# A change to a kernel

A Trainium2 kernel in Tile. Each change is traced through the code before it is run; then its result is given, and at the end why.

## The inputs

From the reference program:

~~~python
D_MODEL = 1024
BATCH = 1
SEQ = 512
DEPTH = 1
DEC_BATCH = 1
DEC_SEQ = 2048
PAST_LEN = 128
HEAD_DIM = 64
N_Q_HEADS = 8
N_KV_HEADS = 2
GQA_GROUP = N_Q_HEADS // N_KV_HEADS
D_ATTN = N_Q_HEADS * HEAD_DIM
D_KV = N_KV_HEADS * HEAD_DIM
WINDOW = 128
BLOCK = 128
POOL_WINDOWS = (2, 4, 8, 16)
N_POOL_GROUPS = len(POOL_WINDOWS)
D_POOL = 256
POOL_GROUP_DIM = D_POOL // N_POOL_GROUPS
D_HYENA = 256
HYENA_ORDER = 2
FILTER_BANDS = 16
FILTER_EMB = 1 + 2 * FILTER_BANDS
FILTER_HIDDEN = 64
N_FILTERS = 2 * HYENA_ORDER
DECAY_FAST_PCT = 0.3
DECAY_SLOW_PCT = 1.5
DECAY_TARGET = 1e-2
SHORT_CONV = 3
D_IN_PROJ = D_ATTN + 2 * D_KV + D_POOL + (HYENA_ORDER + 1) * D_HYENA
D_CAT = D_ATTN + D_POOL + D_HYENA
D_FF = 2816
FFN_CONV = 3
EPS = 1e-6
NEG_INF = -1e30
kernel_name = "hymba_style_bidir_hybrid_encoder"
~~~

The reference program's inputs, by name, type and shape:

~~~text
x_prompt: float32 [1, 512, 1024]
x_sample: float32 [1, 2048, 1024]
norm1_g: float32 [1, 1024]
w_in: float32 [1, 1024, 1792]
q_norm_g: float32 [1, 64]
k_norm_g: float32 [1, 64]
attn_sink: float32 [1, 8]
pool_w: float32 [1, 4, 64, 64]
pool_scale: float32 [1, 256]
hy_conv_w: float32 [1, 3, 768]
hy_conv_b: float32 [1, 768]
filt_w1: float32 [1, 33, 64]
filt_b1: float32 [1, 64]
filt_freq1: float32 [1, 64]
filt_w2: float32 [1, 64, 64]
filt_b2: float32 [1, 64]
filt_freq2: float32 [1, 64]
filt_w3: float32 [1, 64, 1024]
hy_bias: float32 [1, 2, 256]
out_norm_g: float32 [1, 1024]
w_out: float32 [1, 1024, 1024]
norm2_g: float32 [1, 1024]
w_ffn_in: float32 [1, 1024, 5632]
ffn_conv_w: float32 [1, 3, 5632]
ffn_conv_b: float32 [1, 5632]
w_ffn_out: float32 [1, 2816, 1024]
~~~

## The kernel

This version passes the check below. Parts that the changes do not touch are left out, as marked.

~~~python
from contextlib import ExitStack
import itertools
import math
import numpy as np
import concourse.bass as bass
import concourse.tile as tile
from concourse import mybir
from concourse._compat import with_exitstack
F32 = mybir.dt.float32
F32R = mybir.dt.float32r
AF = mybir.ActivationFunctionType
ALU = mybir.AluOpType
PSUM = bass.MemoryType.PSUM
DRAM = bass.MemoryType.DRAM
DM = 1024
KD = DM // 128
# ... lines 17 to 19 left out
EPS = 1e-6
# ... lines 21 to 29 left out
        self.L = L
# ... lines 31 to 36 left out
        self.NB = L // 128
SEQS = {"s": Seq("s", 2048), "p": Seq("p", 512)}
# ... lines 39 to 44 left out
    k1 = np.arange(32, dtype=f8)
# ... lines 46 to 55 left out
    for nm, qs in (("s1a", (0, 2)), ("s1b", (1, 3))):
# ... lines 57 to 71 left out
    for nm, qs in (("i1a", (0, 2)), ("i1b", (1, 3))):
# ... lines 73 to 92 left out
        L, N2, J, R, G, Cp = s.L, s.N2, s.J, s.R, s.G, s.Cp
# ... lines 94 to 165 left out
def _arrays(inputs):
# ... lines 167 to 170 left out
    p = {k: t[k] for k, _ in CONST + MCONST if k in t}
    p["go"], p["fcb"] = cols(x["out_norm_g"][0]), cols(x["ffn_conv_b"][0])
# ... lines 173 to 179 left out
    for h in range(2):
        r = slice(64 * h, 64 * h + 64)
        p["w1"][33 * h:33 * h + 33, r] = x["filt_w1"][0]
        p["w2"][r, r] = x["filt_w2"][0]
    for g in range(4):
        r = slice(64 * (g % 2), 64 * (g % 2) + 64)
        p["poolw"][r, g // 2 * 128 + r.start:g // 2 * 128 + r.stop] = x["pool_w"][0, g]
    p["hyb"][0] = x["hy_bias"][0].reshape(-1)
    two = [np.stack([x[k][0] for k in ks], 1) for ks in (("filt_freq1", "filt_b1", "filt_freq2", "filt_b2"), ("q_norm_g", "k_norm_g", "q_norm_g"))]
    p["fb"], p["qk"] = (np.concatenate([v, v], 0) for v in two)
    p["sink"] = np.broadcast_to(x["attn_sink"][0], (128, 8))
    out = {k: x[k] for k in DIRECT}
    for nm, lay in (("cst", CONST), ("mcst", MCONST)):
        out[nm] = np.ascontiguousarray(np.concatenate([p[k].reshape(128, n) for k, n in lay], 1))
    out.update({k: t[k] for k in TABLES})
    return out
RATIO = 1.2
# ... lines 197 to 204 stand in the diff
class Trunk:
    def __init__(self, ctx, tc, d):
        self.ctx, self.tc, self.nc, self.d = ctx, tc, tc.nc, d
        self.dr = ctx.enter_context(tc.tile_pool(name="dr", bufs=1, space=DRAM, reuse_waits="tile"))
        self.qkv, self.pT, self.kd, self.cat, self.x2, self.act = {}, {}, {}, {}, {}, {}
        for s in SEQS.values():
            n = s.name
            self.qkv[n] = self.dr.tile([s.L, 768], F32, name="qkv" + n)
            self.pT[n] = self.dr.tile([DM, s.L], F32, name="pT" + n)
            self.kd[n] = self.dr.tile([2, 128, 32, s.Cp], F32, name="kd" + n)
            self.cat[n] = self.dr.tile([DM, s.L], F32, name="cat" + n)
            self.x2[n] = self.dr.tile([s.L, DM], F32, name="x2" + n)
            self.act[n] = self.dr.tile([D_FF, s.L], F32, name="act" + n)
    def consts(self, c):
        nc, d = self.nc, self.d
        t = c.tile([128, sum(n for _, n in CONST)], F32, name="cst")
        def ident_load():
            nc.scalar.dma_start(out=t[:, :128], in_=d["cst"][:, :128])
            nc.scalar.dma_start(out=t[:, 128:], in_=d["cst"][:, 128:])
        self.ident_load = ident_load
        self.views(t, CONST)
        self.fcw = self.fcw.rearrange("p (i k) -> p i k", i=3)
        self.mhalf = c.tile([128, 8], F32, name="mhalf")
        nc.vector.memset(self.mhalf, -0.5)
        self.one = c.tile([128, 1], F32, name="one")
        nc.vector.memset(self.one, 1.0)
# ... lines 231 to 248 left out
    def bank(self, i):
        return self.ps.tile([128, 512], F32, tag=f"b{i}", name=f"b{i}")
    def rotate(self, ids):
        it = itertools.cycle(ids)
        return lambda: self.bank(next(it))
    def need(self, key):
        while key not in self.done:
            yield None
    def until(self, t):
        while self.now < t:
            yield None
# ... lines 260 to 262 left out
    def split(self, x, hi, lo):
        nc = self.nc
        self.keep(nc.scalar.activation(hi, x, AF.Copy))
        self.keep(nc.vector.tensor_tensor(lo, x, hi, op=ALU.subtract))
    def mm3(self, ps, lhi, llo, rhi, rlo, start, stop):
        nc = self.nc
        nc.tensor.matmul(ps, lhsT=lhi, rhs=rhi, start=start, stop=False)
        nc.tensor.matmul(ps, lhsT=lhi, rhs=rlo, start=False, stop=False)
        nc.tensor.matmul(ps, lhsT=llo, rhs=rhi, start=False, stop=stop)
    def row(self, pool, src, name):
        t = pool.tile([128, DM], F32, bufs=1, name=name)
        self.nc.sync.dma_start(out=t, in_=src.rearrange("(o f) -> o f", o=1).to_broadcast([128, DM]))
        return t
    def norm_load(self, pool, src, n, bufs):
        x = pool.tile([128, DM], F32, tag="nx", bufs=bufs, name="nx")
        self.nc.sync.dma_start(out=x[:n], in_=src)
        return x
    def norm(self, pool, g, x, n):
        nc = self.nc
        sq = pool.tile([128, DM], F32, tag="nsq", bufs=1, name="nsq")
        ss = pool.tile([128, 1], F32, tag="ss", bufs=3, name="ss")
        self.keep(nc.scalar.activation(sq[:n], x[:n], AF.Square, accum_out=ss[:n]))
        self.keep(nc.vector.tensor_scalar(ss[:n], ss[:n], 1.0 / DM, EPS, op0=ALU.mult, op1=ALU.add))
        r = pool.tile([128, 1], F32, tag="rr", bufs=3, name="rr")
        self.keep(nc.gpsimd.tensor_tensor(r[:n], ss[:n], self.mhalf[:n, 0:1], op=ALU.pow))
        self.keep(nc.vector.scalar_tensor_tensor(x[:n], x[:n], r[:n], g[:n], op0=ALU.mult, op1=ALU.mult))
        return x
    def norm_t(self, xn, n, hi, lo, c0, bank):
        nc = self.nc
        for k0 in range(0, KD, 4):
            ps = bank()
            for i in range(4):
                k = k0 + i
                nc.tensor.transpose(ps[:, i * 128:i * 128 + n], xn[:n, 128 * k:128 * k + 128], self.ident[:n, :n])
            pv = ps.rearrange("p (k t) -> p k t", k=4)[:, :, :n]
# ... lines 298 to 445 stand in the diff
        q = pool.tile([128, 512], F32, tag="q", bufs=1, name="q")
        nc.vector.tensor_scalar(q, x, 1.0 / TWO_PI, MAGIC, op0=ALU.mult, op1=ALU.add)
        nc.vector.tensor_scalar(q, q, MAGIC, None, op0=ALU.subtract)
        for cc in (PI_C1, PI_C2, PI_C3):
            nc.vector.scalar_tensor_tensor(x, q, -cc, x, op0=ALU.mult, op1=ALU.add)
        nc.vector.tensor_scalar(x, x, PI_LIM, -PI_LIM, op0=ALU.min, op1=ALU.max)
    def spectra(self, s, a):
        nc, tc, d = self.nc, self.tc, self.d
        J, G, n = s.J, s.G, s.name
        if "fb" not in self.done:
            self.done.add("fb")
            tc.keep_in_program_order(nc.vector.tensor_tensor(self.fb[:, :, 1], self.fb[:, :, 1], self.fb[:, :, 0], op=ALU.mult))
        with tc.tile_pool(name="spec" + n, bufs=2, side="right", reuse_waits="tile") as pool:
# ... lines 459 to 461 left out
            def first(i):
# ... lines 463 to 482 left out
            for i in range(s.L // 512 + 1):
                nxt = None
                if i < s.L // 512:
                    nxt = first(i)
# ... lines 487 to 544 left out
    def hyena(self, s, jobs, a):
# ... lines 546 to 548 left out
        n, L, R, G, J = s.name, s.L, s.R, s.G, s.J
        C = 128 * len(jobs[0]) // G
# ... lines 551 to 553 left out
        with tc.tile_pool(name="hy" + n, bufs=2, side="right", reuse_waits="tile") as pool:
# ... lines 555 to 603 left out
                    kb = pool.tile([128, nb, C], F32, tag="kb", name="kb")
# ... lines 605 to 714 left out
        n, L = s.name, s.L
# ... lines 716 to 736 left out
                def add(o, x, y):
                    nc.vector.tensor_tensor(o, x, y, op=ALU.add)
# ... lines 739 to 762 left out
        sq = pool.tile([128, 8, 64], F32, tag="sq", bufs=1, name="sq")
        nc.scalar.activation(sq[:, :nh], x, AF.Square)
        ss = pool.tile([128, 8], F32, tag="hss", bufs=2, name="hss")
# ... lines 766 to 770 left out
    def attention(self, s, qb, tb, ob_):
        nc, tc, d = self.nc, self.tc, self.d
        n, L, NB = s.name, s.L, s.NB
        qkv = self.qkv[n].rearrange("(b p) f -> p b f", p=128)
# ... lines 775 to 780 left out
        with tc.tile_pool(name="at" + n, bufs=2, side="right", reuse_waits="tile") as pool:
# ... lines 782 to 849 left out
            def scores(kv, blk, b, ctx):
# ... lines 851 to 854 left out
                k0, k1 = max(0, blk - 1), min(NB, blk + 2)
                nk = (k1 - k0) * 128
# ... lines 857 to 872 left out
                ng = pool.tile([128, 4], F32, tag="ng", name="ng")
                nc.vector.tensor_scalar(ng, mx, -1.0, None, op0=ALU.mult)
                es = pool.tile([128, 4], F32, tag="es", name="es")
                nc.vector.tensor_tensor(es, sk, mx, op=ALU.subtract)
                nc.scalar.activation(es, es, AF.Exp)
                den = pool.tile([128, 4], F32, tag="den", name="den")
                for h in range(4):
                    nc.scalar.activation(sc[h][:, :nk], sc[h][:, :nk], AF.Exp, bias=ng[:, h:h + 1],
                                         accum_out=den[:, h:h + 1])
                nc.vector.tensor_tensor(den, den, es, op=ALU.add)
                nc.vector.reciprocal(den, den)
                for h in range(4):
                    if h < 2:
                        nc.scalar.activation(sc[h][:, :nk], sc[h][:, :nk], AF.Copy, scale=den[:, h:h + 1])
                    else:
                        nc.vector.tensor_scalar(sc[h][:, :nk], sc[h][:, :nk], den[:, h:h + 1], None, op0=ALU.mult)
                for i in range(k1 - k0):
                    todo.append((kv, blk, sc, vv[:, k0 + i - w0, :], i, k1 - k0, self.now + T_SM))
            def product(po, phi, plo, v, i, nkb, kv, blk):
                nc.tensor.matmul(po, lhsT=v, rhs=phi, start=(i == 0), stop=False)
                nc.tensor.matmul(po, lhsT=v, rhs=plo, start=False, stop=(i == nkb - 1))
                if i == nkb - 1:
                    ob = pool.tile([64, 512], F32, tag="ob", name="ob")
                    nc.scalar.activation(ob, po[64:128], AF.Copy)
                    nc.vector.tensor_tensor(ob, po[0:64], ob, op=ALU.add)
# ... lines 898 to 903 stand in the diff
                    yield from self.until(t)
                    ps = tb()
                    for h in range(4):
                        nc.tensor.transpose(ps[:, h * 128:h * 128 + 128], sc[h][:, i * 128:i * 128 + 128], self.ident)
                    phi = pool.tile([128, 512], F32R, tag="phi", name="phi")
                    plo = pool.tile([128, 512], F32R, tag="plo", name="plo")
                    nc.scalar.activation(phi, ps, AF.Copy)
                    nc.vector.tensor_tensor(plo, ps, phi, op=ALU.subtract)
                    if open_:
                        t, args = open_.pop()
                        yield 430
                        yield from self.until(t)
# ... lines 916 to 918 left out
                    open_.append((self.now + T_PT, (self.po, phi, plo, v, i, nkb, kv, blk)))
                    yield 430
            todo, open_ = [], []
            units = [(kv, c, half) for c in range(nch) for kv in range(2) for half in range(2)]
            ctx = yield from prep(*units[0])
            for u, (kv, c, half) in enumerate(units):
                box = []
                def ahead():
                    box.append((yield from prep(*units[u + 1])))
                nxt = ahead() if u + 1 < len(units) else iter(())
                for b in range(2):
                    for cost in itertools.chain(scores(kv, 4 * c + 2 * half + b, b, ctx), outputs(6)):
                        yield cost
                        c2 = next(nxt, None)
                        if c2:
                            yield c2
                yield from nxt
                if box:
# ... lines 937 to 1021 stand in the diff
        with self.tc.tile_pool(name=f"ffp{n}{h0}", bufs=2, side=side, reuse_waits="tile") as pool:
            g2 = self.row(pool, self.d["norm2_g"][0], "g2")
            t, last = h0, None
            while t < h1 or last:
# ... lines 1026 to 1032 stand in the diff
                    yield from self.until(last[1])
                    self.norm_t(*last[0])
                    yield 900
                last = nxt
    def ffn_in(self, s, pool, cvp, hs, h0, t0, T, cuts, bank):
        nc, d = self.nc, self.d
        n, L = s.name, s.L
        hi, lo = hs
        for f in range(NF):
            cvs = []
            for part in range(2):
                m = part * NF + f
                w = pool.tile([128, KD, 128], F32, tag="fw", bufs=2, name="fw")
                nc.sync.dma_start(out=w, in_=d["w_ffn_in"][0, :, m * 128:m * 128 + 128].rearrange("(k p) f -> p k f", p=128))
                whi = pool.tile([128, KD, 128], F32R, tag="fwhi", bufs=3, name="fwhi")
                wlo = pool.tile([128, KD, 128], F32R, tag="fwlo", bufs=3, name="fwlo")
                self.split(w, whi, wlo)
                cv = cvp.tile([128, 1024], F32, tag="cv", bufs=3, name="cv")[:, :T]
                for a, b, c0, c1 in cuts:
                    ps = bank()
                    for k in range(KD):
                        self.mm3(ps[:, :c1 - c0], whi[:, k], wlo[:, k], hi[:, k, c0 - h0:c1 - h0], lo[:, k, c0 - h0:c1 - h0],
                                 k == 0, k == KD - 1)
                        if k < KD - 1:
                            yield 650 * (c1 - c0) / 512
                    nc.scalar.activation(cv[:, a - t0:b - t0], ps[:, a - c0:b - c0], AF.Identity, scale=self.fcw[:, 1, m:m + 1],
                                         bias=self.fcb[:, m:m + 1])
                    for tap in (0, 2):
                        x, y = max(a, 1 - tap), min(b, L + 1 - tap)
                        o = cv[:, x - t0:y - t0]
                        nc.vector.scalar_tensor_tensor(o, ps[:, x + tap - 1 - c0:y + tap - 1 - c0], self.fcw[:, tap, m:m + 1], o,
# ... lines 1064 to 1070 left out
    def wo_load(self, dst, f, raw):
        for h in range(2):
            hs = slice(h * 512, h * 512 + 512)
# ... lines 1074 to 1076 left out
        self.wo[f] = (dst[:, 0], dst[:, 1])
    def act_split(self, pool, raw, tag, bufs):
        hi = pool.tile([128, 512], F32R, tag=tag + "h", bufs=bufs, name=tag + "h")
        lo = pool.tile([128, 512], F32R, tag=tag + "l", bufs=bufs, name=tag + "l")
# ... lines 1081 to 1086 left out
        nc.vector.tensor_tensor(x, ps, x, op=ALU.add)
# ... lines 1088 to 1090 left out
        order = []
# ... lines 1092 to 1115 left out
    def drive(self, main, side, ratio):
        debt = 0.0
        for c in main:
            if c is None:
                c = next(side, -1) if side is not None else None
                if c == -1:
                    side = c = None
                self.now += 200 if c is None else c
                continue
            self.now += c
            debt += c * ratio
            while side is not None and debt > 0:
                c = next(side, -1)
                if c is None:
                    debt = min(debt, CAP)
                    break
                if c < 0:
                    side = None
                else:
                    self.now += c
                    debt -= c + 50
        return side
    def weave(self, x, y):
        for c in x:
            yield c
            c = next(y, None)
            if c:
                yield c
        yield from y
    def mark(self, *key):
        self.done.add(key)
        return
        yield
    def run(self):
        tc, nc, d = self.tc, self.nc, self.d
        S, P = SEQS["s"], SEQS["p"]
        self.done, self.now, self.strict = set(), 0.0, False
        chain = itertools.chain
        c = self.ctx.enter_context(tc.tile_pool(name="const", bufs=1, reuse_waits="tile"))
        self.ps = self.ctx.enter_context(tc.tile_pool(name="ps", bufs=1, space=PSUM, reuse_waits="tile"))
        self.consts(c)
        def pooled(s, a):
            with tc.tile_pool(name="pool" + s.name, bufs=2, side="right", reuse_waits="tile") as pool:
                yield from self.pooling(s, a, pool)
        def big(pool):
# ... lines 1161 to 1167 stand in the diff
        g = self.rotate((0, 1, 2))
        sets = {False: (self.rotate((3, 4, 5, 6, 7)), [self.rotate(b) for b in ((3, 4), (5, 6), (7,))]),
                True: (self.rotate((4, 5, 6, 7)), [self.rotate(b) for b in ((4, 5), (6,), (7,))])}
        def a():
            return sets["up" in self.done][0]()
        def att(i):
            return lambda: sets["up" in self.done][1][i]()
        att = [att(i) for i in range(3)]
        big_ = {}
# ... lines 1177 to 1201 stand in the diff
        wctx = ExitStack()
        pool = wctx.enter_context(tc.tile_pool(name="ffw", bufs=1, reuse_waits="tile"))
        cvp = wctx.enter_context(tc.tile_pool(name="cv", bufs=1, reuse_waits="tile"))
        side = self.drive(self.ffn_in(S, pool, cvp, hA, 0, 0, 1024, cuts[0], fb), side, RATIO_P)
        self.drive(side or (), None, 0)
        hB = hview(big(pa))
        prep = self.drive(self.ffn_in(P, pool, cvp, hp, 0, 0, 512, ((0, 512, 0, 512),), fb),
                          self.ffn_prep(S, "right", hB, 1022, 2048, a), 0.1)
        self.drive(prep or (), None, 0)
        hctx.close()
        pb = self.ctx.enter_context(tc.tile_pool(name="pb", bufs=1, side="right", reuse_waits="tile"))
        po = self.ctx.enter_context(tc.tile_pool(name="ffo", bufs=1, side="right", reuse_waits="tile"))
        self.wo = {}
        def wviews(t):
            t = t.rearrange("p a b -> p (a b)")
            return [t[:, i * 2 * DM:(i + 1) * 2 * DM].rearrange("p (a b) -> p a b", a=2) for i in range(8)]
        def raw():
            return po.tile([128, 512], F32, tag="rw", bufs=2, name="rw")
        def load():
            for f, v in enumerate(wviews(big(pb))):
                self.wo_load(v, f, raw)
                yield 4000
        self.drive(self.ffn_in(S, pool, cvp, hB, 1022, 1024, 1024, cuts[1], self.rotate((0, 1, 2, 3, 4))), load(), 0.1)
        wctx.close()
        with tc.tile_pool(name="woB", bufs=1, reuse_waits="tile") as pw:
# ... lines 1227 to 1236 left out
def kernel(**inputs):
# ... lines 1238 to 1242 left out
    for k, a in vals.items():
        arrays[f"in_{k}_dram"] = a
        aps.append(nc.dram_tensor(f"in_{k}_dram", a.shape, mybir.dt.from_np(a.dtype), kind="ExternalInput").ap())
    order = list(vals)
    for i, (k, L) in enumerate((("y_p", 512), ("y_s", 2048))):
        aps.append(nc.dram_tensor(f"out_{i}_dram", (1, L, DM), F32, kind="ExternalOutput").ap())
# ... lines 1249 to 1253 left out
~~~

## The check

Each version is built for the chip and then run in the instruction-level simulator with its race detector on. The run must end, and the outputs must be finite and agree with the reference within bounds. A version can fail by a data race, a semaphore race, a deadlock, NaN or inf, wrong values, a read of memory that it has not written, or a refusal by the build. The simulator fills memory that was never written with NaN and refuses most reads of bytes that still belong to an earlier tile. Tile gives a tile its slot at its first write; tiles of one tag take their slots in the order in which the code first writes them, while other ready work may be reordered; a deadlock over slots is found when the kernel is built. The race detector takes semaphore waits and drains, with what follows from them, as order. Queue order serves between TensorE's matmuls and transposes, except in the row-tile case below; on another engine it does not order a compute instruction's write after an earlier compute instruction's read, whatever the distance. It also counts as data races, when nothing orders them, two engines on one PSUM bank and 32-partition quadrant, reads included; two matmuls from different row tiles of one tiling mode into one bank and quadrant; and two Pool instructions in which different Q7 cores both read or both write the same 16 partitions, the cores being counted from each operand's start partition. A wait on an engine's compute instruction covers its earlier compute instructions. Most reads of SBUF or PSUM bytes last written under another tensor's name are refused, padding included.

## Change 1, to the kernel above

~~~diff
--- before.py
+++ after.py
@@ -197,8 +197,8 @@
 RATIO_P = 0.35
 CAP = 2000
 START = 10000
-P1 = (0, 1, 2)
-PAIRS = ((0, 0, range(3)), (2, 0, range(7)), (0, 1, range(3, 7)))
+PACE = 3
+GROUPS = ((0, 4), (4, 6), (6, 8))
 T_NORM, T_SIN, T_RMS, T_SM, T_PT, T_INV, T_CONV, T_EV, T_POOL, T_LOAD = 6500, 6000, 7000, 9000, 2500, 4500, 9000, 2500, 2500, 2000
 LAG = 1
 NXB = 2
@@ -298,148 +298,238 @@
             h = hi[:, k0:k0 + 4, c0:c0 + n]
             self.keep(nc.scalar.activation(h, pv, AF.Copy))
             self.keep(nc.vector.tensor_tensor(lo[:, k0:k0 + 4, c0:c0 + n], pv, h.bitcast(F32), op=ALU.subtract))
-    def proj(self, g, steps):
+    def front(self, g):
         nc, tc, d = self.nc, self.tc, self.d
-        order = list(dict.fromkeys(u for _, us in steps for u in us))
-        left = {u: sum(u in us for _, us in steps) for u in order}
-        seen = {u[:2]: set() for u in order}
-        two = ExitStack()
-        with tc.tile_pool(name="proj", bufs=2, reuse_waits="tile") as pool:
-            pools = [pool, two.enter_context(tc.tile_pool(name="proj2", bufs=1, reuse_waits="tile"))]
-            h = {}
-            def rows(u, t):
-                n, c, _ = u
-                r0 = c * 512 + t * 128
-                return self.norm_load(pool, d["x_" + n][0, r0:r0 + 128, :], 128, NXB)
-            def norm(u, t):
-                return self.norm(pool, g1, rows(u, t), 128), self.now + T_NORM
-            def place(u):
-                i = free.pop(0)
-                h[u] = (i, *(pools[i].tile([128, KD, 512], F32R, tag=nm, bufs=1, name=nm) for nm in ("hhi", "hlo")))
-                return h[u][1:]
-            def prep(u):
-                xs = [norm(u, 0), norm(u, 1)]
-                while not free:
-                    yield None
-                hi, lo = place(u)
-                for t in range(4):
-                    x, ts = xs[t]
-                    yield from self.until(ts)
-                    self.norm_t(x, 128, hi, lo, t * 128, g)
-                    if t < 2:
-                        xs.append(norm(u, t + 2))
+        S, P = SEQS["s"], SEQS["p"]
+        rows = [(s.name, t) for s in (S, P) for t in range(s.NB)]
+        NT = len(rows)
+        with tc.tile_pool(name="front", bufs=1, reuse_waits="tile") as pool:
+            two = ExitStack()
+            more = two.enter_context(tc.tile_pool(name="front2", bufs=1, reuse_waits="tile"))
+            st = {"chunks": 0, "rows": 0, "hq": None}
+            H, ready, xs, pend = {}, set(), [], []
+            def load(i):
+                n, t = rows[i % NT]
+                return self.norm_load(pool, d["x_" + n][0, t * 128:t * 128 + 128, :], 128, NXB)
+            def wtile(i):
+                return (pool if i < 3 else more).tile([128, 2, KD * 256], F32R, tag=f"W{i}", name=f"W{i}")
+            def raw():
+                return pool.tile([128, 512], F32, tag="raw", bufs=2, name="raw")
+            def fill_in(dst, c0):
+                wv = d["w_in"][0, :, c0:c0 + 256].rearrange("(k p) f -> p k f", p=128)
+                last = None
+                for k in range(0, KD + 2, 2):
+                    w = None
+                    if k < KD:
+                        w = raw().rearrange("p (k f) -> p k f", k=2)
+                        nc.sync.dma_start(out=w, in_=wv[:, k:k + 2])
+                    if last is not None:
+                        self.split(last, dst[:, 0, k - 2:k], dst[:, 1, k - 2:k])
+                    last = w
+                    yield
+            def fill_out(k, dst):
+                last = None
+                go = self.go[:, k:k + 1]
+                for h in range(3):
+                    w = None
+                    if h < 2:
+                        w = raw()
+                        nc.sync.dma_start(out=w, in_=d["w_out"][0, k * 128:k * 128 + 128, h * 512:h * 512 + 512])
+                    if last is not None:
+                        hi, lo = (dst[:, i, h * 512 - 512:h * 512] for i in range(2))
+                        nc.scalar.activation(hi, last, AF.Copy, scale=go)
+                        nc.vector.scalar_tensor_tensor(lo, last, go, hi.bitcast(F32), op0=ALU.mult, op1=ALU.subtract)
+                    last = w
+                    yield
+                wo[k] = (dst[:, 0], dst[:, 1])
+            def wview(t):
+                return t.rearrange("p a (k f) -> p a k f", k=KD)
+            def norm(i, x):
+                xs.append((self.norm(pool, g1, x, 128), self.now + T_NORM))
+            def place(i):
+                if i < NT:
+                    j = i // 2
+                    if i % 2 == 0:
+                        H[j] = (more if j % 2 else pool).tile([128, 2, KD * 256], F32R, tag=f"h{j % 2}", name=f"h{j % 2}")
+                    v = wview(H[j])
+                    return v[:, 0], v[:, 1], i % 2 * 128
+                if i == NT:
+                    st["hq"] = slots()
+                v = st["hq"][i % 2]
+                return v[:, 0], v[:, 1], 0
+            def slots():
+                t = pool.tile([128, 2, KD * 256], F32R, tag="h0", name="h0")
+                return [t[:, i].rearrange("p (a k t) -> p a k t", a=2, k=KD) for i in range(2)]
+            def feed():
+                for i in range(2, 2 * NT):
+                    while (st["chunks"] < i // 2 - 1) if i < NT else (st["chunks"] < NT // 2 - 1 or st["rows"] < i - NT - 1):
+                        yield None
+                    x, t = xs.pop(0)
+                    yield from self.until(t)
+                    self.norm_t(x, 128, *place(i), g)
+                    if i + 2 < 2 * NT:
+                        norm(i + 2, load(i + 2))
+                    ready.add(i)
                     yield 900
-            def load(m):
-                whi = pool.tile([128, KD, 256], F32R, tag="whi", name="whi")
-                wlo = pool.tile([128, KD, 256], F32R, tag="wlo", name="wlo")
-                wv = d["w_in"][0, :, m * 256:m * 256 + 256].rearrange("(k p) f -> p k f", p=128)
-                def fill():
-                    last = None
-                    for k in range(0, KD + 2, 2):
-                        w = None
-                        if k < KD:
-                            w = pool.tile([128, 2, 256], F32, tag="w", bufs=2, name="w")
-                            nc.sync.dma_start(out=w, in_=wv[:, k:k + 2])
-                        if last is not None:
-                            self.split(last, whi[:, k - 2:k], wlo[:, k - 2:k])
-                        last = w
-                        yield
-                return whi, wlo, fill()
-            def unit(u, m, whi, wlo):
-                n, c, _ = u
-                _, hi, lo = h[u]
-                if m < 3:
-                    for t in range(0, 4, 2):
-                        o = pool.tile([128, 512], F32, tag="o", bufs=2, name="o")
-                        for i in range(2):
-                            ts = slice((t + i) * 128, (t + i) * 128 + 128)
-                            ps = g()
-                            for k in range(KD):
-                                self.mm3(ps[:, :256], hi[:, k, ts], lo[:, k, ts], whi[:, k], wlo[:, k], k == 0, k == KD - 1)
-                                if k % 2 and k < KD - 1:
-                                    yield 650
-                            nc.scalar.activation(o[:, i * 256:i * 256 + 256], ps[:, :256], AF.Copy)
+            def also(it):
+                for c in it:
+                    yield c
+                    st["n"] = st.get("n", 0) + 1
+                    if st["n"] % PACE == 0 and pend:
+                        if next(pend[0], -1) == -1:
+                            pend.pop(0)
+                    c = next(bg, None)
+                    if c:
+                        yield c
+            def wait(i):
+                while i not in ready:
+                    yield next(bg)
+            def finish(gen):
+                while gen in pend:
+                    if next(pend[0], -1) == -1:
+                        pend.pop(0)
+            def project_p(j, m, w):
+                n, t = rows[2 * j]
+                hv = wview(H[j])
+                ps = g()
+                for hh in range(2):
+                    fs = slice(hh * 128, hh * 128 + 128)
+                    for k in range(KD):
+                        self.mm3(ps[:, hh * 256:hh * 256 + 256], w[:, 0, k, fs], w[:, 1, k, fs], hv[:, 0, k], hv[:, 1, k],
+                                 k == 0, k == KD - 1)
+                        if k % 2 and k < KD - 1:
                             yield 650
-                        r0 = c * 512 + t * 128
+                    if hh:
+                        o = pool.tile([128, DM], F32, tag="o", bufs=2, name="o")[:, :512]
+                        nc.scalar.activation(o, ps, AF.Copy)
                         nc.sync.dma_start(
-                            out=self.qkv[n][r0:r0 + 256, m * 256:m * 256 + 256].rearrange("(t p) f -> p t f", p=128),
-                            in_=o.rearrange("p (t f) -> p t f", t=2))
-                else:
-                    for hh in range(2):
-                        o = pool.tile([128, 512], F32, tag="o", bufs=2, name="o")
+                            out=self.pT[n][m * 256:m * 256 + 256, t * 128:t * 128 + 256].rearrange("(h p) t -> p h t", p=128),
+                            in_=o.rearrange("p (h t) -> p h t", h=2))
+                    yield 650
+            def project_qkv(i, ws):
+                n, t = rows[i - NT]
+                hv = st["hq"][i % 2]
+                o = pool.tile([128, DM], F32, tag="o", bufs=2, name="o")
+                for m in range(3):
+                    if m < 2:
                         ps = g()
-                        for k in range(KD):
-                            fs = slice(hh * 128, hh * 128 + 128)
-                            self.mm3(ps, whi[:, k, fs], wlo[:, k, fs], hi[:, k], lo[:, k], k == 0, k == KD - 1)
-                            if k < KD - 1:
-                                yield 650
-                        nc.scalar.activation(o, ps, AF.Copy)
-                        yield 650
-                        r0 = (m - 3) * 256 + hh * 128
-                        nc.sync.dma_start(out=self.pT[n][r0:r0 + 128, c * 512:c * 512 + 512], in_=o)
-            free, ready = [0, 1], set()
-            bg = None
-            first = order.pop(0)
-            xs = [rows(first, 0)]
+                    for k in range(KD):
+                        self.mm3(ps[:, m % 2 * 256:m % 2 * 256 + 256] if m < 2 else ps[:, :256], hv[:, 0, k], hv[:, 1, k],
+                                 ws[m][:, 0, k], ws[m][:, 1, k], k == 0, k == KD - 1)
+                        if k % 2 and k < KD - 1:
+                            yield 650
+                    if m == 1:
+                        nc.scalar.activation(o[:, :512], ps, AF.Copy)
+                    yield 650
+                nc.scalar.activation(o[:, 512:768], ps[:, :256], AF.Copy)
+                nc.sync.dma_start(out=self.qkv[n][t * 128:t * 128 + 128, :], in_=o[:, :768])
+                if t % 4 == 3:
+                    self.done.add(("qkv", n, t // 4))
+            wp, fills = [], []
+            x0 = [load(0)]
             self.ident_load()
             g1 = self.row(pool, d["norm1_g"][0], "g1")
-            xs.append(rows(first, 1))
-            w = load(steps[0][0])
-            next(w[2])
-            hi, lo = place(first)
+            x0.append(load(1))
+            def add_fill(m):
+                wp.append(wview(wtile(m)))
+                fills.append(fill_in(wp[m], 768 + m * 256))
+                pend.append(fills[m])
+            add_fill(0)
+            next(pend[0])
             self.strict = True
-            for t in range(4):
-                self.norm(pool, g1, xs[t], 128)
-                if t:
-                    next(w[2])
-                self.norm_t(xs[t], 128, hi, lo, t * 128, g)
-                if t < 2:
-                    xs.append(rows(first, t + 2))
-            next(w[2])
+            norm(0, x0[0])
+            norm(1, x0[1])
+            for i in range(2):
+                next(pend[0])
+                self.norm_t(xs.pop(0)[0], 128, *place(i), g)
+                ready.add(i)
+            finish(fills[0])
             self.strict = False
-            ready.add(first)
-            for si, (m, us) in enumerate(steps):
-                for _ in w[2]:
-                    pass
-                wn = load(steps[si + 1][0]) if si + 1 < len(steps) else None
-                wait = 0
-                for u in us:
-                    while u not in ready:
-                        if bg is None:
-                            now = order.pop(0)
-                            bg = prep(now)
-                        for c in bg:
-                            yield c
-                        bg = None
-                        ready.add(now)
-                    for c in unit(u, m, *w[:2]):
-                        yield c
-                        wait += 1
-                        if wn and wait % (3 * len(us)) == 1:
-                            next(wn[2], None)
-                        if bg is None and order:
-                            now = order.pop(0)
-                            bg = prep(now)
-                        if bg is not None:
-                            c = next(bg, 0)
-                            if c == 0:
-                                bg = None
-                                ready.add(now)
-                            elif c:
-                                yield c
-                    seen[u[:2]].add(m)
-                    if {0, 1, 2} <= seen[u[:2]]:
-                        self.done.add(("qkv",) + u[:2])
-                    left[u] -= 1
-                    if not left[u]:
-                        free.append(h[u][0])
-                    if all({3, 4, 5, 6} <= v for k, v in seen.items() if k[0] == u[0]):
-                        self.done.add(("pT", u[0]))
-                    if u[0] == "s" and not any(v for k, v in left.items() if k[0] == "s"):
-                        free[:] = [0]
-                        two.close()
-                        self.done.add("room")
-                w = wn
+            for i in range(2, 4):
+                norm(i, load(i))
+            bg = feed()
+            wq, fq = [], []
+            for j in range(NT // 2):
+                yield from wait(2 * j + 1)
+                for m in range(4):
+                    if j == 0:
+                        if m < 3:
+                            add_fill(m + 1)
+                        finish(fills[m])
+                    yield from also(project_p(j, m, wp[m]))
+                    if j == NT // 2 - 1 and m < 3:
+                        wq.append(wview(wtile(m)))
+                        fq.append(fill_in(wq[m], m * 256))
+                        pend.append(fq[m])
+                st["chunks"] += 1
+                if j == S.NB // 2 - 1:
+                    self.done.add(("pT", "s"))
+            self.done.add(("pT", "p"))
+            two.close()
+            self.done.add("room")
+            wo = {}
+            late = None
+            for i in range(NT, 2 * NT):
+                yield from wait(i)
+                if i == NT:
+                    for f in fq:
+                        finish(f)
+                for c in also(project_qkv(i, wq)):
+                    yield c
+                    if late is None and ("c", "s") in self.done:
+                        late = two.enter_context(tc.tile_pool(name="front3", bufs=1, reuse_waits="tile"))
+                        for k in range(3):
+                            pend.append(fill_out(k, late.tile([128, 2, DM], F32R, name=f"wo{k}")))
+                st["rows"] += 1
+            yield from self.need(("c", "s"))
+            if late is None:
+                late = two.enter_context(tc.tile_pool(name="front3", bufs=1, reuse_waits="tile"))
+                for k in range(3):
+                    pend.append(fill_out(k, late.tile([128, 2, DM], F32R, name=f"wo{k}")))
+            for i in range(3):
+                v = wtile(i).rearrange("p a f -> p (a f)").rearrange("p (w a f) -> p w a f", w=2, a=2)
+                for h in range(2):
+                    k = 3 + 2 * i + h
+                    if k < KD:
+                        pend.append(fill_out(k, v[:, h]))
+            hv = slots()
+            def prep(t):
+                ts = slice(t * 128, t * 128 + 128)
+                ca = pool.tile([128, DM], F32, tag="nx", bufs=NXB, name="ca").rearrange("p (k t) -> p k t", k=KD)
+                nc.sync.dma_start(out=ca, in_=self.cat["s"][:, ts].rearrange("(k p) t -> p k t", p=128))
+                x = pool.tile([128, DM], F32, tag="o", bufs=2, name="x")
+                nc.sync.dma_start(out=x, in_=d["x_s"][0, ts, :])
+                sq = pool.tile([128, DM], F32, tag="nsq", bufs=1, name="osq").rearrange("p (k t) -> p k t", k=KD)
+                return self.out_prep(ca, sq, hv[t % 2][:, 0], hv[t % 2][:, 1]) + (x,)
+            def ahead(t):
+                yield from self.need(("at", "s", t))
+                box.append(prep(t))
+            def rest():
+                while pend:
+                    if next(pend[0], -1) == -1:
+                        pend.pop(0)
+                    yield from self.until(self.now + T_LOAD)
+            box = []
+            bg = iter(())
+            more_w = rest()
+            for _ in itertools.takewhile(lambda _: len(wo) < 3, more_w):
+                yield None
+            yield from ahead(0)
+            ready_at = self.now + T_NORM
+            for t in range(S.NB):
+                hi, lo, sq, x = box.pop(0)
+                yield from self.until(ready_at)
+                r = self.out_scale(pool, g, sq, GROUPS)
+                nxt = ahead(t + 1) if t + 1 < S.NB else iter(())
+                next(nxt, None)
+                for c in self.out_product(g, hi, lo, x, r, GROUPS, wo, more_w):
+                    yield c
+                    next(nxt, None)
+                yield from nxt
+                ready_at = self.now + (0 if t else T_NORM)
+                nc.sync.dma_start(out=self.x2["s"][t * 128:t * 128 + 128, :], in_=x)
+                self.done.add(("x2", "s", t))
+            two.close()
     def filt_sin(self, pool, ps, li, x):
         nc = self.nc
         nc.scalar.activation(x, ps, AF.Identity, scale=self.fb[:, li, 0:1], bias=self.fb[:, li, 1:2])
@@ -898,6 +988,8 @@
                     nc.sync.dma_start(
                         out=self.cat[n][kv * 256:kv * 256 + 256, blk * 128:blk * 128 + 128].rearrange("(h p) t -> p h t", p=64),
                         in_=ob.rearrange("p (h t) -> p h t", h=4))
+                    if kv:
+                        self.done.add(("at", n, blk))
             def outputs(keep):
                 while len(todo) > keep:
                     kv, blk, sc, v, i, nkb, t = todo.pop(0)
@@ -937,85 +1029,70 @@
                     ctx = box[0]
             yield from outputs(0)
             product(*open_.pop()[1])
-    def out_proj(self, s, bank, side, groups, src, key, bufs):
+    def out_prep(self, ca, sq, hi, lo):
+        nc = self.nc
+        nc.gpsimd.tensor_tensor(sq, ca, ca, op=ALU.mult)
+        self.split(ca, hi, lo)
+        for k0, k1 in GROUPS:
+            w = (k1 - k0) // 2
+            while w:
+                nc.gpsimd.tensor_tensor(sq[:, k0:k0 + w], sq[:, k0:k0 + w], sq[:, k0 + w:k0 + 2 * w], op=ALU.add)
+                w //= 2
+        return hi, lo, sq
+    def out_scale(self, pool, bank, sq, groups):
+        nc = self.nc
+        ps = bank()
+        ss = pool.tile([128, 3], F32, tag="oss", bufs=2, name="oss")
+        for i, (k0, k1) in enumerate(groups):
+            nc.tensor.matmul(ps[:, i:i + 1], lhsT=sq[:, k0], rhs=self.one, start=True, stop=True)
+            nc.vector.tensor_scalar(ss[:, i:i + 1], ps[:, i:i + 1], 1.0 / (128 * (k1 - k0)), EPS, op0=ALU.mult, op1=ALU.add)
+        r = pool.tile([128, 3], F32, tag="or", bufs=3, name="or")
+        nc.gpsimd.tensor_tensor(r, ss, self.mhalf[:, :3], op=ALU.pow)
+        return r
+    def out_product(self, bank, hi, lo, x, r, groups, wo, more=iter(())):
+        nc = self.nc
+        for h in range(2):
+            hs = slice(h * 512, h * 512 + 512)
+            for i, (k0, k1) in enumerate(groups):
+                ps = bank()
+                for k in range(k0, k1):
+                    while k not in wo:
+                        yield next(more)
+                    self.mm3(ps, hi[:, k], lo[:, k], wo[k][0][:, hs], wo[k][1][:, hs], k == k0, k == k1 - 1)
+                    if k < k1 - 1:
+                        yield 650
+                nc.vector.scalar_tensor_tensor(x[:, hs], ps, r[:, i:i + 1], x[:, hs], op0=ALU.mult, op1=ALU.add)
+                yield 650
+    def out_proj(self, s, bank, src, key):
         nc, tc, d = self.nc, self.tc, self.d
         n, L = s.name, s.L
-        kb, ke = groups[0][0], groups[-1][1]
-        nk = ke - kb
-        with tc.tile_pool(name=f"outp{n}{kb}", bufs=bufs, side=side, reuse_waits="tile") as pool:
+        with tc.tile_pool(name=f"outp{n}", bufs=1, side="right", reuse_waits="tile") as pool:
             wo, raws = {}, {}
-            for k in range(kb, ke + 2):
-                if k < ke:
+            for k in range(KD + 2):
+                if k < KD:
                     raws[k] = pool.tile([128, DM], F32, tag="ca" if k % 2 else "ox", name="raw")
                     nc.sync.dma_start(out=raws[k], in_=d["w_out"][0, k * 128:k * 128 + 128, :])
                     yield from self.until(self.now + T_LOAD)
-                if k - 2 >= kb:
+                if k >= 2:
                     j = k - 2
                     hi, lo = (pool.tile([128, DM], F32R, bufs=1, name=f"ow{nm}{j}") for nm in ("hi", "lo"))
                     nc.scalar.activation(hi, raws[j], AF.Copy, scale=self.go[:, j:j + 1])
                     nc.vector.scalar_tensor_tensor(lo, raws[j], self.go[:, j:j + 1], hi.bitcast(F32), op0=ALU.mult, op1=ALU.subtract)
                     wo[j] = (hi, lo)
             yield from self.need((key, n))
-            def prep(t):
+            for t in range(L // 128):
                 ts = slice(t * 128, t * 128 + 128)
-                ca = pool.tile([128, DM], F32, tag="ca", name="ca")
-                ca = ca[:, :nk * 128].rearrange("p (k t) -> p k t", k=nk)
-                nc.sync.dma_start(out=ca, in_=self.cat[n][kb * 128:ke * 128, ts].rearrange("(k p) t -> p k t", p=128))
+                ca = pool.tile([128, DM], F32, tag="ca", name="ca").rearrange("p (k t) -> p k t", k=KD)
+                nc.sync.dma_start(out=ca, in_=self.cat[n][:, ts].rearrange("(k p) t -> p k t", p=128))
                 x = pool.tile([128, DM], F32, tag="ox", name="ox")
                 nc.sync.dma_start(out=x, in_=src[ts, :])
-                sq = pool.tile([128, nk, 128], F32, tag="osq", bufs=1, name="osq")
-                nc.scalar.activation(sq, ca, AF.Square)
-                hi = pool.tile([128, nk, 128], F32R, tag="chi", name="chi")
-                lo = pool.tile([128, nk, 128], F32R, tag="clo", name="clo")
-                self.split(ca, hi, lo)
-                for k0, k1 in groups:
-                    k0, w = k0 - kb, (k1 - k0) // 2
-                    while w:
-                        nc.gpsimd.tensor_tensor(sq[:, k0:k0 + w], sq[:, k0:k0 + w], sq[:, k0 + w:k0 + 2 * w], op=ALU.add)
-                        w //= 2
-                return hi, lo, x, sq
-            def scale(sq):
-                ps = bank()
-                ss = pool.tile([128, 3], F32, tag="oss", bufs=2, name="oss")
-                for i, (k0, k1) in enumerate(groups):
-                    nc.tensor.matmul(ps[:, i:i + 1], lhsT=sq[:, k0 - kb], rhs=self.one, start=True, stop=True)
-                    nc.vector.tensor_scalar(ss[:, i:i + 1], ps[:, i:i + 1], 1.0 / (128 * (k1 - k0)), EPS, op0=ALU.mult, op1=ALU.add)
-                r = pool.tile([128, 3], F32, tag="or", bufs=3, name="or")
-                ng = len(groups)
-                nc.gpsimd.tensor_tensor(r[:, :ng], ss[:, :ng], self.mhalf[:, :ng], op=ALU.pow)
-                return r
-            def before(t):
-                if kb:
-                    yield from self.need(("x2", n, t, kb))
-            yield from before(0)
-            nxt = prep(0)
-            yield from self.until(self.now + T_NORM)
-            r = scale(nxt[3])
-            for t in range(L // 128):
-                hi, lo, x, _ = nxt
-                ready = 0
-                if t + 1 < L // 128 and bufs > 1:
-                    nxt = prep(t + 1)
-                    ready = self.now + T_NORM
-                for h in range(2):
-                    hs = slice(h * 512, h * 512 + 512)
-                    for i, (k0, k1) in enumerate(groups):
-                        ps = bank()
-                        for k in range(k0, k1):
-                            self.mm3(ps, hi[:, k - kb], lo[:, k - kb], wo[k][0][:, hs], wo[k][1][:, hs], k == k0, k == k1 - 1)
-                            if k < k1 - 1:
-                                yield 650
-                        nc.vector.scalar_tensor_tensor(x[:, hs], ps, r[:, i:i + 1], x[:, hs], op0=ALU.mult, op1=ALU.add)
-                        yield 650
+                sq, hi, lo = (pool.tile([128, KD, 128], dt, tag=nm, name=nm) for nm, dt in (("osq", F32), ("chi", F32R), ("clo", F32R)))
+                self.out_prep(ca, sq, hi, lo)
+                yield from self.until(self.now + T_NORM)
+                r = self.out_scale(pool, bank, sq, GROUPS)
+                yield from self.out_product(bank, hi, lo, x, r, GROUPS, wo)
                 nc.sync.dma_start(out=self.x2[n][t * 128:t * 128 + 128, :], in_=x)
-                self.done.add(("x2", n, t, ke))
-                if t + 1 < L // 128:
-                    if bufs == 1:
-                        yield from before(t + 1)
-                        nxt = prep(t + 1)
-                        ready = self.now + T_NORM
-                    yield from self.until(ready)
-                    r = scale(nxt[3])
+                self.done.add(("x2", n, t))
     def ffn_prep(self, s, side, hs, h0, h1, bank):
         n = s.name
         hi, lo = hs
@@ -1026,7 +1103,7 @@
                 nxt = None
                 if t < h1:
                     e = min(h1, t // 128 * 128 + 128)
-                    yield from self.need(("x2", n, t // 128, KD))
+                    yield from self.need(("x2", n, t // 128))
                     nxt = (self.norm(pool, g2, self.norm_load(pool, self.x2[n][t:e, :], e - t, 2), e - t), e - t, hi, lo, t - h0, bank), self.now + T_NORM
                     t = e
                 if last:
@@ -1161,7 +1238,6 @@
             return pool.tile([128, 2, KD * 1026], F32R, tag="h", name="h")
         def hview(t):
             return [t[:, i, :KD * 1026].rearrange("p (k t) -> p k t", k=KD) for i in range(2)]
-        A, B, C = (0, 4), (4, 6), (6, 8)
         cuts = (((0, 343, 0, 344), (343, 685, 342, 686), (685, 1024, 684, 1026)),
                 ((1024, 1365, 1022, 1366), (1365, 1707, 1364, 1708), (1707, 2048, 1706, 2048)))
         mc = self.ctx.enter_context(tc.tile_pool(name="mconst", bufs=1, side="right", reuse_waits="tile"))
@@ -1177,25 +1253,22 @@
         def norm_s():
             big_["pa"] = pa = self.ctx.enter_context(tc.tile_pool(name="pa", bufs=1, side="right", reuse_waits="tile"))
             big_["hA"] = hA = hview(big(pa))
-            yield from self.weave(self.out_proj(S, a, "right", (C,), self.x2["s"], "c", 1),
-                                  chain(self.ffn_prep(S, "right", hA, 0, 1026, a), self.mark("hA")))
+            yield from self.ffn_prep(S, "right", hA, 0, 1026, a)
+            self.done.add(("hA",))
         hctx, hp = ExitStack(), []
         def prep_p():
             yield from self.need("up")
             hpool = hctx.enter_context(tc.tile_pool(name="hP", bufs=1, reuse_waits="tile"))
             hp.extend(hpool.tile([128, KD, 512], F32R, name=f"hp{i}") for i in range(2))
             yield from self.ffn_prep(P, "right", hp, 0, 512, a)
-        steps = [(m, [("s", i, k), ("s", i + 1, k)]) for i, k, ms in PAIRS for m in ms]
-        steps += [(m, [("p", 0, 0)]) for m in (3, 4, 5, 6, 0, 1, 2)]
         def consts():
             yield from self.until(START)
             self.mixer_consts(mc)
-        side = chain(consts(), self.spectra(S, a), self.attention(S, *att), pooled(S, a), self.mark("ab", "s"),
-                     self.hyena(S, [[0], [1]], a), self.mark("c", "s"), norm_s(), self.spectra(P, a), self.attention(P, *att),
+        side = chain(consts(), self.spectra(S, a), self.spectra(P, a), pooled(S, a), self.hyena(S, [[0], [1]], a), self.mark("c", "s"),
+                     self.attention(S, *att), norm_s(), self.need("up"), self.attention(P, *att),
                      pooled(P, a), self.hyena(P, [[0, 1]], a), self.mark("cat", "p"),
-                     self.out_proj(P, a, "right", (A, B, C), d["x_p"][0], "cat", 1), prep_p())
-        main = chain(self.proj(g, steps), self.out_proj(S, g, "left", (A, B), d["x_s"][0], "ab", 2), self.need(("hA",)))
-        side = self.drive(main, side, RATIO)
+                     self.out_proj(P, a, d["x_p"][0], "cat"), prep_p())
+        side = self.drive(chain(self.front(g), self.need(("hA",))), side, RATIO)
         self.done.add("up")
         pa, hA = big_["pa"], big_["hA"]
         fb = self.rotate((0, 1, 2, 3))
~~~

### Trace

1. Hunks in order.
 - Constants: `P1`, `PAIRS` go; `PACE`, `GROUPS` come.
 - `proj` becomes `front`: pools `front`, `front2`, `front3`; tags `W0`–`W3`, `h0`, `h1`, `raw`, `o`, `nx`, `nsq`; banks 0–2 through `g`; DRAM `pT`, `qkv`, `cat`, `x2`.
 - `product` adds the key `("at", n, blk)`.
 - `out_proj` is split into `out_prep`, `out_scale`, `out_product` and a one-pool `out_proj` for P.
 - `ffn_prep` waits on `("x2", n, t // 128)`.
 - `run`: `A, B, C` and `steps` go; the side chain is reordered; main is `front`.

2. Counts of the row feed. `S.NB` = 16 and `P.NB` = 4, so `NT` = 20 and there are 10 chunks of two rows. Rows 0 and 1 are normalised before `feed`; `feed` takes i = 2..39. For i = 4 (chunk 2, tag `h0`) the gate is `st["chunks"] < 1`, so chunk 0, the previous user of `h0`, has been traced. For i = 18 (chunk 9, `h1`) it needs 8 chunks, so chunk 7 is done. For i = 20 it needs 9 chunks, so chunk 8, the last user of `h0`, is done before `slots()` takes that tag. For i = 22 it needs `rows` >= 1, so row 20's products are traced before `hq[0]` is rewritten. No tile is overwritten before its readers in program order; this closes.

3. Can `wait` exhaust `bg`, which inside a generator would raise? The last `ready.add(39)` is followed by `yield 900`, so `wait(39)` leaves first. Within `until`, `feed` yields None and `drive` advances `now`. Closed.

4. Weight fills. `fill_in` makes 5 steps, k = 0, 2, 4, 6, 8, holding at most two `raw` tiles, and `bufs=2`. Only `pend[0]` is advanced, so two fills never interleave. At j = 0, `add_fill(m + 1)` precedes `finish(fills[m])`, and `finish` drains in list order through fill m. So `W{m}` is wholly written before `project_p(0, m, ...)`. At j = 9, `wtile(m)` for m < 3 is renewed after `project_p(9, m)` is traced. `W3` and `h1` lie in `front2`, closed after the last chunk. Closed.

5. Does the bank rotation lock? `project_p` holds one bank over seven yields, and `norm_t` takes two per call, so two `norm_t` calls can come back to the held bank. Its next tile then waits for matmuls traced later. Those matmuls need chunk j's rows and `W{m}`, not the waiting transposes, which are for chunk j + 1. Other ready work may be reordered, so no cycle forms.

6. `project_p` in PSUM. One `ps = g()` precedes `for hh in range(2)`; hh = 0 writes columns 0–255 and hh = 1 columns 256–511. The second `start` clears written bits over the whole bank, not data, as the Trainium skill's PSUM page states, and the first group is already complete. The copy at `if hh:` reads 512 columns, all written in this tile. Closed.

7. `project_qkv`, by hand for the first row, i = 20. The lines are `for m in range(3):`, `if m < 2:`, `ps = g()`.
 - m = 0: a tile in bank x; `m % 2 * 256` = 0, so columns 0–255 of x are written.
 - m = 1: the condition is still true, so `ps` becomes a new tile in the next bank that `g` gives, y. The slice is `ps[:, 256:512]`, so only columns 256–511 of y's tile are written. Then `if m == 1: nc.scalar.activation(o[:, :512], ps, AF.Copy)` reads all 512 columns of y's tile.
 - m = 2: no new tile; `ps[:, :256]` of y is written and copied to `o[:, 512:768]`.

 Question: who writes columns 0–255 of y's tile before the m = 1 copy?

8. Search for a writer. Between `ps = g()` at m = 1 and the copy, the only matmuls into this tile are the `mm3` calls on `ps[:, 256:512]`. The `norm_t` calls woven in by `also` take tiles of their own. The m = 2 matmuls on `ps[:, :256]` come after the copy in program order, so the copy must precede them. `start=True` clears bits of the whole bank but writes only the named columns. So nothing writes columns 0–255 under this name before the read.

9. What lies there? Banks 0, 1 and 2 have served `norm_t` (four transposes of 128 columns) and `project_p` (512 columns) many times by i = 20. The bytes in columns 0–255 of y were last written under an earlier tile's name. The check refuses a read of such bytes, so neither NaN nor a finite wrong value is met first. The q columns 0–255 from m = 0 in bank x are never read by anything, which also confirms the loss. This happens for each of the 20 rows, on any schedule.

10. Could something stop the version earlier? Space: `front` holds W0–W2 48 KiB, `h0` 16, `raw` 4, `nx` 8, `nsq` 4, `o` 8, `g1` 4, so 92 KiB, and `front2` adds 32, for 124. The old `proj` held 120 by the same sum (88 and 32). The growth is 4 KiB; the right-hand pools' tiles are partly left out, so the total cannot be formed.

11. `fill_out` views: a W tile of 4096 elements is read as w = 2, a = 2, f = 1024, so k = 3..7 fill five halves and `if k < KD` skips k = 8. `late` gives k = 0..2. `out_product` pulls `next(more)` only while k is missing from `wo`, and the fill that sets it is still in `rest`. Closed.

12. Progress between main and side. `front` needs `("c", "s")`, set before `attention(S)`, and then `("at", "s", t)`, set at kv = 1 after kv = 0 of the same block. `norm_s` needs `("x2", "s", t)`, which `front` adds after each row. Whenever main yields None, `drive` advances side. The attention's wait for rows is in left-out lines, but the `("qkv", n, t // 4)` keys are added every fourth row. No build-time cycle is seen.

13. `out_prep` on Pool: `sq`, `ca` are in SBUF, start at partition 0 and keep each core on its own partitions, so GpSimd is legal. `out_scale` writes all three columns of `ss` before the `pow`. In P's `out_proj` with `bufs=1`, `raws[2]` waits for `raws[0]`'s readers, which do not depend on it. Closed.

14. Weighing: the only certain fault is step 7, the copy at m = 1 of a PSUM tile whose first half nobody wrote. The simulator meets it at the first row after the chunks, before any output. Wrong values would follow from the lost q columns, but the refused read comes first. A space refusal remains a small, unprovable alternative. The forecast is a read of memory that still holds another tile's data.

Verdict before the run: it reads memory that it has not written, or goes out of bounds (chance of passing: 3 in 100).

### Result

The version read memory that it had not written, or went out of bounds.

~~~text
RuntimeError: Attempt to read data for psum tensor b1_4070 (id: 224) accessed memory that's potentially conflicting with
  - b1_3884 (line 250, id: 221)
~~~

## Trying a fix

Steps 7 to 9 found this fault. `b1_4070` is the tile opened at m = 1 in `project_qkv`, and `b1_3884` is an earlier tile of tag `b1`, whose bytes remain. Line 250 is printed with the latter. The repair must keep m = 1 in m = 0's tile and open one at m = 2.

~~~diff
--- before.py
+++ after.py
@@ -412,5 +412,5 @@
                 o = pool.tile([128, DM], F32, tag="o", bufs=2, name="o")
                 for m in range(3):
-                    if m < 2:
+                    if m != 1:
                         ps = g()
                     for k in range(KD):
~~~

With tiles opened at m = 0 and m = 2, the 512-column copy reads two written halves, and the last copy reads 256 written columns. Each row still takes two tiles, so bank rotation and space stay equal; only the first tile is held longer, through m = 1. The build had already completed, which favours the space total. What remains is a fault behind this one, in `out_product` or the reordered side chain; none is seen. Chance of passing: 85 in 100.

The patched version passed the check.

The run confirms that one line clears the refused read; the patched version was not run on a chip. The patch cures the fault: m = 0 and m = 1 now share the tile that the 512-column copy reads, two tiles per row stay, and nothing of the change is given up. "The repair must keep m = 1 in m = 0's tile" is too strong: a tile and a copy for each m would also serve.

## Why change 1 failed

The check's rule decides: most reads of bytes last written under another tensor's name are refused, and the m = 1 copy's read is one of them. Before the change, the `if m < 3:` branch of `unit` took `ps = g()` for each group and copied only `ps[:, :256]`, which that group had written.

On the chip the `qkv` values would be wrong too: `o[:, :256]` takes whatever the bank held, since the Trainium skill's PSUM page says `first_mm` clears bits, not data. This was not run.

The trace in hindsight. The forecast was right, and steps 7 to 9 decided it.

Steps 10 and 12 rested in part on left-out lines.

The first result shows that the build finished, so a space refusal (step 10) and a slot deadlock at build (steps 5 and 12) were settled for the failing version. The pass settles them for the patched version too.

To carry over. When a change packs several matmul groups into one PSUM tile, list for each loop trip which tile and columns are written, and check that every column of the evacuating read was written in that same tile.
